# A change to a kernel

A Trainium2 kernel in raw Bass. Each change is traced through the code before it is run; then its result is given, and at the end why.

## The inputs

From the reference program:

~~~python
D_MODEL = 1024
BATCH = 1
SEQ = 512
DEPTH = 1
DEC_BATCH = 8
DEC_SEQ = 4
PAST_LEN = 2048
PAGE_SIZE = 128
HEAD_DIM = 64
N_Q_HEADS = 16
N_KV_HEADS = 2
GQA_GROUP = N_Q_HEADS // N_KV_HEADS
WINDOW = 128
ROPE_THETA = 10000.0
POOL_WIDTH = D_MODEL
POOL_WINDOWS = (2, 4, 8, 16)
N_POOL_GROUPS = len(POOL_WINDOWS)
POOL_GROUP_WIDTH = POOL_WIDTH // N_POOL_GROUPS
POOL_STATE_LEN = max(POOL_WINDOWS) - 1
N_EXPERT_GROUPS = 4
EXPERTS_PER_GROUP = 8
N_EXPERTS = N_EXPERT_GROUPS * EXPERTS_PER_GROUP
TOP_K_INNER = 2
D_EXPERT = 512
MOE_BLOCK = 128
RMS_EPS = 1e-6
Q_W = N_Q_HEADS * HEAD_DIM
KV_W = N_KV_HEADS * HEAD_DIM
OFF_K = Q_W
OFF_V = OFF_K + KV_W
OFF_U = OFF_V + KV_W
OFF_GA = OFF_U + POOL_WIDTH
OFF_GP = OFF_GA + D_MODEL
IN_W = OFF_GP + D_MODEL
kernel_name = 'hybrid_swa_sink_pool_hmoe_step'
_drawn_inputs = setup_inputs
def setup_inputs(seed: int = 0) -> dict:
    key = jax.random.key(seed)
    ks = jax.random.split(key, 24)
    L = DEPTH
    C = POOL_GROUP_WIDTH
    nrm = lambda k, shape, scale: jax.random.normal(k, shape, jnp.float32) * scale
    return {
        'x_prompt': nrm(ks[0], (BATCH, SEQ, D_MODEL), 1.0),
        'x_sample': nrm(ks[1], (DEC_BATCH, DEC_SEQ, D_MODEL), 1.0),
        'cache_k': nrm(ks[2], (L, DEC_BATCH, WINDOW, N_KV_HEADS, HEAD_DIM), 1.0),
        'cache_v': nrm(ks[3], (L, DEC_BATCH, WINDOW, N_KV_HEADS, HEAD_DIM), 1.0),
        'state_pool': nrm(ks[4], (L, DEC_BATCH, POOL_STATE_LEN, POOL_WIDTH), 1.0),
        'norm_mix_g': 1.0 + nrm(ks[5], (L, D_MODEL), 0.05),
        'w_in': nrm(ks[6], (L, D_MODEL, IN_W), D_MODEL ** -0.5),
        'q_norm_g': 1.0 + nrm(ks[7], (L, HEAD_DIM), 0.05),
        'k_norm_g': 1.0 + nrm(ks[8], (L, HEAD_DIM), 0.05),
        'attn_sinks': nrm(ks[9], (L, N_Q_HEADS), 1.0),
        'w_attn_branch': nrm(ks[10], (L, Q_W, D_MODEL), Q_W ** -0.5),
        'pool_mix_w': nrm(ks[11], (L, N_POOL_GROUPS, C, C), C ** -0.5),
        'pool_scale': 1.0 + nrm(ks[12], (L, POOL_WIDTH), 0.1),
        'w_pool_branch': nrm(ks[13], (L, POOL_WIDTH, D_MODEL), POOL_WIDTH ** -0.5),
        'w_out': nrm(ks[14], (L, D_MODEL, D_MODEL), D_MODEL ** -0.5),
        'norm_ffn_g': 1.0 + nrm(ks[15], (L, D_MODEL), 0.05),
        'w_route_group': nrm(ks[16], (L, D_MODEL, N_EXPERT_GROUPS), D_MODEL ** -0.5),
        'b_route_group': nrm(ks[17], (L, N_EXPERT_GROUPS), 0.01),
        'w_route_expert': nrm(ks[18], (L, D_MODEL, N_EXPERTS), D_MODEL ** -0.5),
        'b_route_expert': nrm(ks[19], (L, N_EXPERTS), 0.01),
        'w_expert_gate': nrm(ks[20], (L, N_EXPERTS, D_MODEL, D_EXPERT), D_MODEL ** -0.5),
        'w_expert_up': nrm(ks[21], (L, N_EXPERTS, D_MODEL, D_EXPERT), D_MODEL ** -0.5),
        'w_expert_down': nrm(ks[22], (L, N_EXPERTS, D_EXPERT, D_MODEL), D_EXPERT ** -0.5),
    }
def setup_inputs(seed=0):
    import zlib
    import numpy as np
    out = dict(_drawn_inputs(seed))
    spreads = {}
    factors = {'q_norm_g': 3.873, 'attn_sinks': 4.606, 'b_route_group': 6.363, 'b_route_expert': 5.149}
    for name, (base, spread) in spreads.items():
        noise = np.random.default_rng([zlib.crc32(name.encode()), seed]).standard_normal(out[name].shape)
        drawn = base * np.exp(spread * noise) if base else spread * noise
        out[name] = __import__('jax').numpy.asarray(drawn.astype(out[name].dtype))
    for name, factor in factors.items():
        out[name] = (out[name] * factor).astype(out[name].dtype)
    return out
~~~

## The kernel

This version passes the check below. Parts that the changes do not touch are left out, as marked.

~~~python
from contextlib import ExitStack
import numpy as np
import concourse.bass as bass
from concourse import mybir
ALU = mybir.AluOpType
ACT = mybir.ActivationFunctionType
AX_X = mybir.AxisListType.X
F32 = mybir.dt.float32
BF16 = mybir.dt.bfloat16
U32 = mybir.dt.uint32
I32 = mybir.dt.int32
P = 128
D = 1024
KD = D // P
SEQ = 512
DEC_B, DEC_S = 8, 4
DEC = DEC_B * DEC_S
T = SEQ + DEC
NT = 5
ROWS = [P, P, P, P, DEC]
HALF = T // 2
PAST_LEN = 2048
HD = 64
NKV, NI = 2, 8
# ... lines 25 to 30 left out
NG, EG = 4, 8
NE = NG * EG
DE = 512
JX, JH = D // P, DE // P
C = 64
ROWS_SORTED = 2 * T
NOV = (ROWS_SORTED - 1) // C
NOBODY = 1024
N_CHUNK = 10
BIAS = 4096
UNROLL = 10
MASKED = -1.0e30
NEVER = -3.0e38
ORDER = [4, 0, 1, 2, 3]
# ... lines 45 to 47 left out
CONST = {}
# ... lines 49 to 52 left out
    CONST[_name] = (_at, _n)
    _at += _n
NCONST = _at
NFIRST = CONST["dec_mask"][0]
def constants():
# ... lines 58 to 63 left out
    for row in range(P):
        bb, s = row // 64, row % DEC_S
# ... lines 66 to 93 left out
def above(eng, sem, value):
    if isinstance(value, int) and value <= 0:
        return
    eng.wait_ge(sem, value)
def build(nc, a, o):
    with ExitStack() as ctx:
        def sb(name, shape, dt=F32):
            return ctx.enter_context(nc.sbuf_tensor(name, shape, dt))
        def sem(name):
            return ctx.enter_context(nc.semaphore(name))
        const = sb("const", [P, NCONST])
# ... lines 105 to 113 left out
        eps = sb("eps", [P, 1])
        r_bias = sb("r_bias", [P, NG + NE])
        stat = sb("stat", [P, 3, NT])
# ... lines 117 to 123 stand in the diff
                return v
            names = "abcd"[:len(shape)]
            return v.rearrange(f"p ({' '.join(names)}) -> p {' '.join(names)}", **dict(zip(names, shape)))
        def area(at, *shape):
            n = int(np.prod(shape))
            assert at + n <= ARENA
            return split(arena[:, at:at + n], shape)
# ... lines 131 to 168 left out
        probs = [area(at, 2048) for at in (11968, 23936)]
        probsT = [area(at, 512) for at in (14016, 14528, 25984, 26496)]
        d_probs = area(23936, 4, 256)
# ... lines 172 to 200 stand in the diff
        count = sb("count", [P, NE])
        item = sb("item", [P, 2, NOV])
        item_i = sb("item_i", [P, NOV], I32)
# ... lines 204 to 206 left out
        list_i = sb("list_i", [C, NE], U32)
        list_w = sb("list_w", [C, 2, NE])
# ... lines 209 to 212 left out
        ps = ctx.enter_context(nc.psum_tensor("ps", [P, 8, 512], F32))
        def cc(name, *shape):
            at, n = CONST[name]
            return split(const[:, at:at + n], shape or (n,))
        ident = cc("ident")
        before_bf, ones_bf = (cbf[:, n * P:(n + 1) * P] for n in range(2))
# ... lines 219 to 230 left out
        const_in = sem("const_in")
        route_in = sem("route_in")
# ... lines 233 to 238 stand in the diff
        w_in = [sem(f"w_in{s}") for s in range(4)]
# ... lines 240 to 286 left out
        x2_ready = sem("x2_ready")
# ... lines 288 to 301 left out
        count_ready = sem("count_ready")
        hit_ready = sem("hit_ready")
        list_ready = sem("list_ready")
        weights_listed = sem("weights_listed")
        rows_listed = sem("rows_listed")
        dec_written = sem("dec_written")
        half_moved = [sem(f"half_moved{b}") for b in range(4)]
        last_written = sem("last_written")
        item_ready = sem("item_ready")
# ... lines 311 to 320 stand in the diff
        item_own = sem("item_own")
        xe_ready = sem("xe_ready")
# ... lines 323 to 325 left out
        gu_ready = sem("gu_ready")
        silu_ready = sem("silu_ready")
# ... lines 328 to 364 left out
        def blocks(n):
            at = entry_words(entry(n))
# ... lines 367 to 387 left out
        def take_probsT(eng, copy, k):
            eng.wait_ge(pT_ready, k + 1)
            above(eng, o_ready, turns[k][0])
            copy(probsT[k % 4], ps[:, 4 - 4 * (k % 2), :]).then_inc(pT_taken[k % 2], 1)
        at = [SCRATCH]
# ... lines 393 to 400 left out
        wide = take(2, NE)
# ... lines 402 to 405 left out
        def half_no(j, c):
            return 0 if j == 0 else (NT - 1) * c + j
        def last_half(j):
            return half_no(j, 1)
        def half_of(h):
# ... lines 411 to 436 stand in the diff
            return h if e == 0 else 3 * NE - 3 + h if e == NE - 1 else 3 * e - 1 + h
        def down_no(e):
            return 3 * NE - 1 if e == NE - 1 else min(3 * e + 4, 3 * NE - 4)
# ... lines 440 to 446 left out
        PIECES = 4
# ... lines 448 to 451 left out
        def piece(n, q):
            rows = area(CHUNK_AT[n % N_CHUNK], PIECES, 4096 // PIECES)[:, q]
            part, e = chunk_of[n]
            if part < 2:
                return rows, a["w_gu"][expert_at(e), part][:, q].rearrange("p u n -> p (u n)")
# ... lines 457 to 463 stand in the diff
        @block.sync
        def _(sp):
# ... lines 466 to 475 left out
            sp.dma_start(const[:, 0:NFIRST], a["const"][:, 0:NFIRST]).then_inc(ident_in, 16)
# ... lines 477 to 521 left out
            sp.dma_start(w_route[:, :, NG:], k_major(a["w_expert"])).then_inc(route_in, 16)
# ... lines 523 to 529 stand in the diff
                    sp.dma_start(w_up(n), a["w_gu"][expert_at(e), part]).then_inc(chunk_in[n % N_CHUNK], 16)
# ... lines 531 to 536 left out
            sp.wait_ge(out_ready, half_no(NT - 1, 0) + 1)
            load_chunk(EARLY)
            sp.wait_ge(out_ready, LAST + 1)
            load_chunk(EARLY + 1)
            sp.wait_ge(x2_ready, LAST + 1)
            sp.dma_start(half_cols(o["y"], LAST), x_half(LAST)).then_inc(last_written, 16)
            load_chunk(N_CHUNK - 1)
            for n in range(N_CHUNK, 3 * NE):
                part, e = chunk_of[n - N_CHUNK]
                if in_pieces(n):
                    for q in range(PIECES):
# ... lines 548 to 551 left out
                        rows, source = piece(n, q)
# ... lines 553 to 577 left out
        def _(pool):
# ... lines 579 to 594 left out
            pool.dma_start(o["ks"][:, WIN - DEC_S:, :], k_rows[0:DEC, 4, :]).then_inc(kv_out, 16)
            pool.dma_start(o["vs"][:, WIN - DEC_S:, :], v_rows[0:DEC, 4, :]).then_inc(kv_out, 16)
# ... lines 597 to 601 left out
            pool.tensor_copy(split(u_decT.rearrange("p k n -> p (k n)"), (KD, DEC_B, DEC_S)),
# ... lines 603 to 629 stand in the diff
                    in_=y_rows[s][0:C, :], in_offset=None, compute_op=ALU.add,
# ... lines 631 to 637 stand in the diff
                for q in range(2):
                    pool.wait_ge(y_taken[q], e + 1)
                above(pool, y_out[(e + 1) % 2], 16 * ((e + 1) // 2))
# ... lines 641 to 643 left out
            with pool.If(n_item > 0):
                pool.wait_ge(y_out[1], 16 * (NE // 2))
                with pool.Fori(0, n_item) as i:
                    pool.wait_ge(rows_listed, i + 2)
# ... lines 648 to 655 left out
        def _(act):
            def copy(out, in_):
                return act.activation(out, in_, ACT.Copy)
# ... lines 659 to 667 left out
            for n in range(3 * NT):
                u, t = n // NT, tile_of[n]
                r, s, bank = ROWS[t], n % 2, 4 + n % 4
# ... lines 671 to 684 left out
                elif u == 0:
                    act.wait_ge(zeros_set, 4)
                    for v in range(NKV):
                        rows = slice(64 + 32 * v, 96 + 32 * v)
# ... lines 689 to 827 left out
            def square(h):
                j, c = half_of(h)
                t = ORDER[j]
                act.wait_ge(x2_ready, h + 1)
# ... lines 832 to 846 left out
            def take_turned(h):
                act.wait_ge(turned, h + 1)
                above(act, logit_ready, h - 1)
                if h == 0:
# ... lines 851 to 877 stand in the diff
            def take_hidT(e, s):
                act.wait_ge(hidT_ready, e + 1)
                copy(hidT[s], split(ps[:, 4, s * JH * C:(s + 1) * JH * C], (JH, C))).then_inc(hidT_taken, 1)
            def do_silu(e, s, scale):
                act.wait_ge(gu_ready, e + 1)
                if isinstance(e, int) and e == 0:
                    act.wait_ge(weights_listed, 1)
                act.activation(silu, ps[0:C, 2 + s, :], ACT.Silu, scale=scale).then_inc(silu_ready, 1)
            def root_of(e):
                return list_w[0:C, 1, e:e + 1]
            def take_y(e, s, turn):
                act.wait_ge(dn_ready, e + 1)
# ... lines 890 to 913 stand in the diff
            act.wait_ge(item_ready, 1)
            n_item = act.value_load(n_item_i[0:1, 0:1], min_val=0, max_val=NOV)
# ... lines 916 to 922 stand in the diff
        @block.vector
        def _(dve):
            own = [0]
            def link(ins):
                own[0] += 1
                ins.then_inc(dve_own, 1)
                dve.wait_ge(dve_own, own[0])
            def over(v, n):
                return v.unsqueeze(2).to_broadcast((v.shape[0], v.shape[1], n))
            def across(v, n):
                return v.unsqueeze(1).to_broadcast((v.shape[0], n, v.shape[1]))
            tt, ts, stt = dve.tensor_tensor, dve.tensor_scalar, dve.scalar_tensor_tensor
            dve.wait_ge(g_in, 16)
            def gained(t):
                r, at = ROWS[t], t * P
                dve.wait_ge(xT_in[t], 16)
                tt(hU[:, :, at:at + r], x_cols[t], over(g_mix[:], r), ALU.mult).then_inc(hT_ready, 1)
# ... lines 940 to 969 left out
                dve.tensor_copy(before_bf, cc("before"))
# ... lines 971 to 1258 left out
            def add_out(j, c):
# ... lines 1260 to 1262 left out
                if h == 0:
                    dve.wait_ge(x_dec_in, 16)
                    for q, cols in enumerate(slice(at, at + D // 4) for at in range(0, D, D // 4)):
# ... lines 1266 to 1276 stand in the diff
                dve.wait_ge(ssq2_ready, half_no(j, 0) + 1)
                ts(half_ms[0:r, t:t + 1], ssq[0:r, 0, t:t + 1], 1.0 / D, EPS, ALU.mult, ALU.add).then_inc(half_ms_ready, 1)
# ... lines 1279 to 1283 left out
            def choice(j):
# ... lines 1285 to 1293 left out
                base = r_bias[0:r, :]
                if j > 0:
                    base = part_logits[0:r, t, :]
# ... lines 1297 to 1310 left out
                side = split(cc("side"), (EG, NG)).rearrange("p e g -> p g e")[0:r]
# ... lines 1312 to 1319 left out
                ts(g_diff[0:r, t, :], gl, gm, None, ALU.subtract)
                tt(e_diff[0:r, t:t + 1], m2, m1, ALU.subtract)
# ... lines 1322 to 1345 stand in the diff
            tt(w_route, w_route, over(g_ffn[:], NG + NE), ALU.mult).then_inc(route_scaled, 1)
# ... lines 1347 to 1350 left out
            link(dve.memset(e_diff, 0.0))
# ... lines 1352 to 1359 stand in the diff
                if j == 3:
                    hits(0)
            for j in range(1, NT):
                add_out(j, 1)
                if j == 1:
# ... lines 1365 to 1370 stand in the diff
                inverse2(j)
                if j > 1:
# ... lines 1373 to 1380 stand in the diff
                link(dve.tensor_copy(cum[0][:, NE:], v))
# ... lines 1382 to 1386 left out
            def take_x(e, s):
                dve.wait_ge(xe_ready, e + 1)
                tt(xT[s], split(ps[:, x_bank(s), :], (JX, C)), over(g_ffn[:], C), ALU.mult).then_inc(xe_taken, 1)
            def hidden(e, s, weight):
                dve.wait_ge(silu_ready, e + 1)
                stt(hid, silu, weight, ps[64:64 + C, 2 + s, :], ALU.mult, ALU.mult)\
                    .then_inc(hid_ready, 1)
            def take_y(e, s, turn):
                dve.wait_ge(dn_ready, e + 1)
                above(dve, y_out[s], 16 * turn)
                dve.sem_inc(passed, 1)
                dve.tensor_copy(y_rows[s][0:C, 0:512], ps[0:C, 6 + s, :]).then_inc(y_taken[0], 1)
            def column(table, e):
# ... lines 1400 to 1407 stand in the diff
                if not last:
# ... lines 1409 to 1415 stand in the diff
                    at[0] += n
                    return split(const[:, at[0] - n:at[0]], shape)
                more, before, base = (take(NE) for _ in range(3))
# ... lines 1419 to 1432 stand in the diff
                link(tt(sel, sel, tmp, ALU.mult))
                for c, v in enumerate((cc("expert_id"), base)):
                    link(tt(tmp, sel, across(v, NOV), ALU.mult))
                    link(dve.tensor_reduce(item[:, c, :], tmp, AX_X, ALU.add))
                link(ts(steps, cc("item"), float(C), None, ALU.mult))
                link(tt(item[:, 1, :], item[:, 1, :], steps, ALU.add))
                link(tt(tmp, sel, across(cc("side"), NOV), ALU.mult))
                link(dve.tensor_reduce(steps, tmp, AX_X, ALU.add))
                link(tt(item[:, 1, :], item[:, 1, :], steps, ALU.mult))
# ... lines 1442 to 1451 stand in the diff
            link(tt(g_share, g_share, stat[:, 2, :], ALU.mult))
            link(ts(w_second, e_exp, 1.0, None, ALU.add))
            link(dve.reciprocal(w_second, w_second))
            link(tt(w_first, g_share, w_second, ALU.mult))
            link(tt(w_second, w_first, e_exp, ALU.mult))
# ... lines 1457 to 1472 stand in the diff
            step(NE - 1, 1, NE // 2 - 1, last=True)
            take_y(NE - 1, 1, NE // 2 - 1)
            def list_item(i):
# ... lines 1476 to 1478 left out
                for c in range(2):
                    ts(item_rank[:, c, :], rank[:, c, :], chunk, None, ALU.subtract).then_inc(item_own, 1)
                    dve.wait_ge(item_own, i * N_ITEM + (c * 2 + 1))
                    tt(hit[:, c], across(cc("place"), NT), over(item_rank[:, c, :], C), ALU.is_equal).then_inc(item_own, 1)
                dve.wait_ge(item_own, i * N_ITEM + 4)
                dve.sem_inc(hit_ready, 1)
                dve.wait_ge(list_ready, i + 3)
                for c, out in enumerate((item_list_i[:, :], item_list_w[:, 0:1], item_list_w[:, 1:2])):
                    stt(item_tmp[:], cc("expert_id")[0:C, :], item[0:C, 0, bass.ds(i, 1)],
                        ps[0:C, 0, c * NE:(c + 1) * NE], ALU.is_equal, ALU.mult).then_inc(item_own, 1)
# ... lines 1489 to 1491 left out
                    ts(out, item_row[:], float(NOBODY) if c == 0 else 0.0, None, ALU.add).then_inc(item_own, 1)
                    dve.wait_ge(item_own, i * N_ITEM + (c * 3 + 7))
                stt(mark_tmp, across(cc("expert_id"), NT), item[:, 0, bass.ds(i, 1)], mark[:, :, 0:NE],
                    ALU.is_equal, ALU.mult).then_inc(item_own, 1)
                dve.wait_ge(item_own, i * N_ITEM + 14)
                dve.tensor_reduce(item_mark[:], mark_tmp, AX_X, ALU.add).then_inc(item_own, 1)
# ... lines 1498 to 1504 stand in the diff
            n_item = dve.value_load(n_item_i[0:1, 0:1], min_val=0, max_val=NOV)
# ... lines 1506 to 1512 left out
        def _(pe):
            mm, transpose = pe.matmul, pe.transpose
            def rotT(n):
# ... lines 1516 to 1521 left out
                if u == 0:
                    transpose(ps[:, n % 2, 0:r], k_rows[0:r, t, :], ident[0:r, 0:r]).then_inc(rotT_ready, 1)
# ... lines 1524 to 1533 left out
            for n in range(3 * NT):
                u, t = n // NT, tile_of[n]
                r, w, bank = ROWS[t], (256 if u == 0 else 512), 4 + n % 4
# ... lines 1537 to 1566 left out
            FACTORS = {"1": ("11", "11"), "2": ("12", "21"), "6": (1, "t2"), "7": (2, "t3"), "5": (0, "t1"),
# ... lines 1568 to 1763 left out
            def route(h):
# ... lines 1765 to 1775 left out
                at = 36 * t if c == 1 else 36 * (NT + t)
                ks = range(KD) if h == 0 else range(4 * c, 4 * c + 4)
                for k in ks:
                    rows = dec_x2T[:, k, :] if h == 0 else x2T[(h - 1) % 2][:, k % 4, :]
# ... lines 1780 to 1792 left out
            def tile_list(j):
                t = ORDER[j]
                r = ROWS[t]
                pe.wait_ge(hit_ready, j + 1)
                for c in range(2):
                    ins = mm(ps[0:C, 5, 0:NE], hit[0:r, c, t, :], pick[0:r, c, t, 0, :], start=j == 0 and c == 0,
                             stop=j == NT - 1 and c == 1)
                if j == NT - 1:
                    ins.then_inc(list_ready, 1)
# ... lines 1802 to 1804 left out
            for h in range(1, 2 * NT - 1):
# ... lines 1806 to 1812 left out
                if h == 3:
# ... lines 1814 to 1849 stand in the diff
                        r = ROWS[t]
                        ins = mm(out, hit[0:r, c, t, :], pick[0:r, c, t, first:first + n, :],
                                 start=c == 0 and t == 0, stop=c == 1 and t == NT - 1)
                ins.then_inc(list_ready, 1)
            def before_transposing(sem, value):
                pe.wait_ge(sem, value)
# ... lines 1856 to 1863 stand in the diff
                for h, used in enumerate((ga_used, gu_ready)):
                    pieces = h == 1 and isinstance(e, int) and e == NE - 1
                    if not pieces:
                        pe.wait_ge(chunk_in[(n + h) % N_CHUNK], chunk_landed(n + h) + more[h])
                    w = w_up(n + h)
                    for jj in range(JX // 2):
                        if pieces:
                            pe.wait_ge(last_up[jj], 16)
                        j = h * (JX // 2) + jj
                        mm(ps[0:C, 2 + s, :], xT[s][:, j, :], w[:, jj, 1, :], start=j == 0, stop=j == JX - 1)
                        ins = mm(ps[64:64 + C, 2 + s, :], xT[s][:, j, :], w[:, jj, 0, :], start=j == 0, stop=j == JX - 1)
                        if isinstance(e, int) and e == 0 and jj < PIECES - 1:
                            ins.then_inc(first_pieces, 1)
                    ins.then_inc(used, 1)
            def turn_hid(e, s):
                before_transposing(hid_ready, e + 1)
                rows, own = split(hid, (JH, P)), slice(0, C)
# ... lines 1881 to 1887 stand in the diff
                    pe.wait_ge(chunk_in[n % N_CHUNK], chunk_landed(n) + more)
# ... lines 1889 to 1894 stand in the diff
                        ins = mm(ps[64 * q:64 * q + C, 6 + s, :], hidT[s][:, j, :], w_down(n)[:, j, 512 * q:512 * q + 512],
# ... lines 1896 to 1920 stand in the diff
            assert not in_pieces(2 + N_CHUNK)
            pe.wait_ge(item_ready, 1)
            n_item = pe.value_load(n_item_i[0:1, 0:1], min_val=0, max_val=NOV)
            with pe.If(n_item > 0):
# ... lines 1925 to 1931 stand in the diff
                    down(i + NE, 0, 2, i * 16 + 16 * filled)
# ... lines 1933 to 1985 left out
~~~

## The check

Each version is built for the chip and then run in the instruction-level simulator with its race detector on. The run must end, and the outputs must be finite and agree with the reference within bounds. A version can fail by a data race, a semaphore race, a deadlock, NaN or inf, wrong values, a read of memory that it has not written, or a refusal by the build. The simulator fills memory that was never written with NaN and refuses most reads of bytes that still belong to an earlier tile.

## Change 1, to the kernel above

~~~diff
--- before.py
+++ after.py
@@ -117,7 +117,7 @@
         z_stat = sb("z_stat", [P, 2, 3, 8])
         a_stat = sb("a_stat", [P, 2, 4, 8])
         d_stat = sb("d_stat", [P, 4, 4])
-        ARENA = 53952
+        ARENA = 53152
         arena = sb("arena", [P, ARENA])
         def split(v, shape):
             if len(shape) == 1:
@@ -172,29 +172,31 @@
         w_out = [area(4096 * c, KD, 512) for c in range(2)]
         x_dec = const[:, CONST["cos"][0]:CONST["cos"][0] + D]
         SPLITS = 44160
-        split_rows = split(area(SPLITS, 4 * 3 * D // 2).bitcast(BF16), (4, 3, D))
-        split_dec = area(SPLITS + 4 * 3 * D // 2, D // 2).bitcast(BF16)
-        x_halves = [area(at, 512) for at in (13888, 14400, 50816, 51328)]
+        split_rows = split(area(SPLITS, 3 * 3 * D // 2).bitcast(BF16), (3, 3, D))
+        split_dec = area(SPLITS + 3 * 3 * D // 2, D // 2).bitcast(BF16)
+        last_rows = area(49280, D)
+        x_halves = [area(at, 512) for at in (13888, 14400, 50304)]
+        rest = area(50816, 512)
         pick = area(12288, 2, NT, 3, NE)
         hit = area(13248, 2, NT, C)
         w_route = area(14912, KD, NG + NE)
-        x2T = [area(51840 + 512 * c, 4, P) for c in range(2)]
-        dec_x2T = area(51840, KD, DEC)
-        SCRATCH, SCRATCH_END = 52864, 53120
-        hot = [split(area(53120 + NT * C // 2 * s, NT * C // 2).bitcast(BF16), (NT, C)) for s in range(2)]
-        mark_tmp = area(53120 + NT * C // 2, NT, NE)
-        rest = area(53440, 512)
+        x2T = [area(51328 + 512 * c, 4, P) for c in range(2)]
+        dec_x2T = area(51328, KD, DEC)
+        SCRATCH, SCRATCH_END = 52352, 52608
+        hot = split(area(52608, 2 * (NT - 1) * C // 2).bitcast(BF16), (2, NT - 1, C))
+        hot_last = area(52864, 2, C)
+        mark_tmp = area(52992, NT, NE)
         CHUNK_AT = [8192] + [19584 + 4096 * c for c in range(6)] + [0, 4096, 15488]
         EARLY = 7
-        x_picked = area(51840, 512)
-        y_rows = [area(50816, D)[64 * s:64 * s + C, :] for s in range(2)]
+        x_picked = [area(51328 + 512 * s, 512) for s in range(2)]
+        y_rows = [area(50304, D)[64 * s:64 * s + C, :] for s in range(2)]
         xT = [area(13888 + s * 512, JX, C) for s in range(2)]
         hid = silu = area(14912, DE)[0:C, :]
         hid_words = CONST["cos"][0] + NE * 8 + NOV * NE
         hidT = [area(SCRATCH, JH, C), split(const[:, hid_words:hid_words + JH * C], (JH, C))]
         part_logits = split(const[:, CONST["before"][0]:CONST["before"][0] + (NT - 1) * (NG + NE)], (NT - 1, NG + NE))
         one_hot_bf = sb("one_hot_bf", [P, NT, NE], BF16)
-        mark = sb("mark", [P, NT, NE + 1])
+        mark = sb("mark", [P, NT, NE])
         item_mark = sb("item_mark", [P, NT])
         side_hot = a_stat[:].rearrange("p s c v -> p s (c v)")
         first_place = sb("first_place", [1, NE], BF16)
@@ -233,6 +235,7 @@
         x_in = [sem(f"x_in{t}") for t in range(NT)]
         x_dec_in = sem("x_dec_in")
         half_in = [sem(f"half_in{b}") for b in range(4)]
+        last_half_in = sem("last_half_in")
         cache_in = sem("cache_in")
         state_in = sem("state_in")
         w_full = [sem(f"w_full{s}") for s in range(2)]
@@ -311,10 +314,9 @@
         chunk_in = [sem(f"chunk_in{s}") for s in range(N_CHUNK)]
         last_up = [sem(f"last_up{j}") for j in range(JX // 2)]
         last_down = [sem(f"last_down{j}") for j in range(JH)]
-        upper_ready = sem("upper_ready")
         rest_ready = sem("rest_ready")
-        middle_ready = sem("middle_ready")
-        split_ready = sem("split_ready")
+        parts_taken = sem("parts_taken")
+        lower_ready = sem("lower_ready")
         hot_ready = sem("hot_ready")
         picked = sem("picked")
         x_staged = sem("x_staged")
@@ -411,26 +413,25 @@
             return ((h - 1) % (NT - 1) + 1, (h - 1) // (NT - 1)) if h else (0, 1)
         def out_bank(h):
             return h % 4
+        LAST = 2 * NT - 2
         def x_half(h):
-            return x_halves[(h - 1) % 4]
+            return last_rows[:, h // LAST * 512:(h // LAST + 1) * 512] if h % 4 == 0 else x_halves[(h - 1) % 4]
         def half_cols(v, h):
             j, c = half_of(h)
             t = ORDER[j]
             return v[t * P:(t + 1) * P, c * 512:(c + 1) * 512]
-        LAST = 2 * NT - 2
-        def parts_upto(h):
-            return h + 2
+        SPLIT_HALVES = [h for h in range(LAST) if h == 0 or h % 4]
+        def high_words(v):
+            return v.bitcast(BF16).rearrange("p (n two) -> p two n", two=2)[:, 1, :]
         def split_parts(h):
             j, c = half_of(h)
             if h == 0:
-                own, shifted = slice(0, DEC), slice(DEC, 2 * DEC)
-                return [(x_dec[own, cols], split_dec[own, cols], rest[shifted, :], split_dec[shifted, cols],
-                         split_dec[2 * DEC:3 * DEC, cols]) for cols in (slice(0, 512), slice(512, D))]
+                own = slice(0, DEC)
+                return [(x_dec[own, cols], rest[DEC * n:DEC * (n + 1), :], split_dec[own, cols], split_dec[DEC:2 * DEC, cols],
+                         split_dec[2 * DEC:3 * DEC, cols]) for n, cols in enumerate((slice(0, 512), slice(512, D)))]
             upper, middle, lower = (split_rows[:, ORDER[j], n, c * 512:(c + 1) * 512] for n in range(3))
-            return [(x_half(h), upper, rest, middle, lower)]
-        def first_part(h):
-            return 0 if h == 0 else h + 1
-        SPLIT_PAIRS = [(t, n) for t in ORDER for n in range(3 if t < NT - 1 else 1)]
+            return [(x_half(h), rest, upper, middle, lower)]
+        SELECT = [[(0, 0)]] + [[(j, n) for n in range(3)] for j in range(1, NT - 1)] + [[(NT - 1, 0)]]
         def x_bank(s):
             return (1, 5)[s]
         def up_no(e, h):
@@ -457,7 +458,7 @@
             return rows, a["w_ed"][expert_at(e)][:, q]
         def base_written(eng):
             for b in range(4):
-                eng.wait_ge(half_moved[b], 48 if b < 3 else 32)
+                eng.wait_ge(half_moved[b], 48 if b < 3 else 16)
             eng.wait_ge(last_written, 16)
             eng.wait_ge(dec_written, 16)
         block = ctx.enter_context(nc.Block())
@@ -523,7 +524,8 @@
             sp.dma_start(g_ffn[:], a["g_ffn"]).then_inc(route_in, 16)
             sp.dma_start(x_dec[0:DEC, :], a["x"][SEQ:, :]).then_inc(x_dec_in, 16)
             for h in range(1, 5):
-                sp.dma_start(x_half(h), half_cols(a["x"], h)).then_inc(half_in[(h - 1) % 4], 16)
+                sp.dma_start(x_half(h), half_cols(a["x"], h)).then_inc(half_in[h - 1], 16)
+            sp.dma_start(x_half(LAST), half_cols(a["x"], LAST)).then_inc(last_half_in, 16)
             def load_chunk(n):
                 part, e = chunk_of[n]
                 if part < 2:
@@ -603,27 +605,18 @@
                              uT[:, :, UP + SEQ:].rearrange("p k (b u) -> p k b u", b=DEC_B)[:, :, :, UP:]).then_inc(u_dec_copied, 1)
             pool.wait_ge(u_dec_copied, 1)
             pool.dma_start(o["us_T"], u_decT).then_inc(nu_out, 16)
-            def split_half(h):
-                for p, (x, upper, left, middle, lower) in enumerate(split_parts(h), first_part(h)):
-                    pool.wait_ge(upper_ready, p + 1)
-                    above(pool, split_ready, p)
-                    pool.tensor_tensor(left, x, upper, ALU.subtract).then_inc(rest_ready, 1)
-                    pool.wait_ge(middle_ready, p + 1)
-                    pool.tensor_tensor(lower, left, middle, ALU.subtract).then_inc(split_ready, 1)
             pool.wait_ge(x2_ready, 1)
             pool.dma_start(o["y"][SEQ:, :], x_dec[0:DEC, :]).then_inc(dec_written, 16)
-            split_half(0)
             for h in range(1, LAST):
                 pool.wait_ge(x2_ready, h + 1)
                 pool.dma_start(half_cols(o["y"], h), x_half(h)).then_inc(half_moved[(h - 1) % 4], 16)
-                split_half(h)
-                if 1 < h < 6:
-                    pool.wait_ge(half_moved[(h - 2) % 4], 16)
+                if 1 < h < 5:
+                    pool.wait_ge(half_moved[h - 2], 16)
                     pool.wait_ge(turned, h)
                     pool.wait_ge(ssq2_ready, h)
-                    pool.dma_start(x_half(h + 3), half_cols(a["x"], h + 3)).then_inc(half_moved[(h + 2) % 4], 16)
-            pool.wait_ge(x2_ready, LAST + 1)
-            split_half(LAST)
+                    pool.wait_ge(parts_taken, h)
+                    pool.wait_ge(rest_ready, h)
+                    pool.dma_start(x_half(h + 3), half_cols(a["x"], h + 3)).then_inc(half_moved[h - 2], 16)
             def add_y(index, s):
                 pool.indirect_dma_start(
                     out=o["y"], out_offset=bass.IndirectOffsetOnAxis(ap=index, axis=0),
@@ -631,7 +624,7 @@
                     bounds_check=T - 1, oob_is_err=False).then_inc(y_out[s], 16)
             pool.wait_ge(dec_written, 16)
             for bb in range(4):
-                pool.wait_ge(half_moved[bb], 48 if bb < 3 else 32)
+                pool.wait_ge(half_moved[bb], 48 if bb < 3 else 16)
             pool.wait_ge(last_written, 16)
             pool.wait_ge(rows_listed, 1)
             for e in range(NE):
@@ -851,27 +844,27 @@
                     copy(dec_x2T, split(ps[:, 4, 0:KD * DEC], (KD, DEC))).then_inc(x2T_taken, 1)
                     return
                 copy(x2T[(h - 1) % 2], split(ps[:, 4, :], (4, P))).then_inc(x2T_taken, 1)
-            def take_upper(h):
+            def take_parts(h):
+                k = SPLIT_HALVES.index(h)
                 act.wait_ge(x2_ready, h + 1)
-                for x, upper, left, middle, lower in split_parts(h):
-                    copy(upper, x).then_inc(upper_ready, 1)
-            def take_middle(h):
-                for p, (x, upper, left, middle, lower) in enumerate(split_parts(h), first_part(h)):
-                    act.wait_ge(rest_ready, p + 1)
-                    copy(middle, left).then_inc(middle_ready, 1)
+                for x, left, upper, middle, lower in split_parts(h):
+                    copy(upper, high_words(x))
+                act.wait_ge(rest_ready, k + 1)
+                for x, left, upper, middle, lower in split_parts(h):
+                    ins = copy(middle, high_words(left))
+                ins.then_inc(parts_taken, 1)
             square(0)
             root2(0)
-            take_upper(0)
             take_turned(0)
-            take_middle(0)
+            take_parts(0)
             for h in range(1, LAST + 1):
                 square(h)
                 if h >= NT:
                     root2(h - NT + 1)
-                take_upper(h)
                 if h < LAST:
                     take_turned(h)
-                take_middle(h)
+                if h in SPLIT_HALVES:
+                    take_parts(h)
             act.wait_ge(choice_ready, NT)
             act.activation(g_exp, g_diff, ACT.Exp)
             act.activation(e_exp, e_diff, ACT.Exp).then_inc(gexp_ready, 1)
@@ -890,24 +883,26 @@
                 above(act, y_out[s], 16 * turn)
                 act.sem_inc(passed, 1)
                 copy(y_rows[s][0:C, 512:1024], ps[64:64 + C, 6 + s, :]).then_inc(y_taken[1], 1)
-            def stage_x(e):
+            def stage_x(e, s, bank=0):
                 act.wait_ge(picked, e + 1)
-                above(act, xe_ready, e)
-                copy(x_picked, ps[:, 0, :]).then_inc(x_staged, 1)
-            stage_x(0)
-            stage_x(1)
+                above(act, xe_ready, e - 1)
+                copy(x_picked[s], ps[:, bank, :]).then_inc(x_staged, 1)
+            stage_x(0, 0)
+            stage_x(1, 1, 3)
             do_silu(0, 0, root_of(0))
-            stage_x(2)
+            do_silu(1, 1, root_of(1))
+            take_hidT(0, 0)
+            stage_x(2, 0)
             base_written(act)
-            for e in range(1, NE):
+            take_y(0, 0, 0)
+            for e in range(2, NE):
                 s = e % 2
                 take_hidT(e - 1, 1 - s)
                 if e == NE - 1:
                     take_y(e - 1, 1 - s, (e - 1) // 2)
                 do_silu(e, s, root_of(e))
-                if e + 2 < NE:
-                    stage_x(e + 2)
-                if e < NE - 1:
+                if e + 1 < NE:
+                    stage_x(e + 1, 1 - s)
                     take_y(e - 1, 1 - s, (e - 1) // 2)
             take_hidT(NE - 1, 1)
             take_y(NE - 1, 1, NE // 2 - 1)
@@ -916,7 +911,7 @@
             with act.If(n_item > 0):
                 with act.Fori(0, n_item) as i:
                     act.wait_ge(rows_listed, i + 2)
-                    stage_x(i + NE)
+                    stage_x(i + NE, 0)
                     do_silu(i + NE, 0, item_list_w[0:C, 1:2])
                     take_hidT(i + NE, 0)
                     take_y(i + NE, 0, i + NE // 2)
@@ -1266,11 +1261,24 @@
                         ins = tt(x_dec[0:r, cols], ps[DEC * q:DEC * (q + 1), 0, 0:D // 4], x_dec[0:r, cols], ALU.add)
                 else:
                     if h < 5:
-                        dve.wait_ge(half_in[(h - 1) % 4], 16)
+                        dve.wait_ge(half_in[h - 1], 16)
+                    elif h == LAST:
+                        dve.wait_ge(last_half_in, 16)
                     else:
                         dve.wait_ge(half_moved[(h - 1) % 4], 32)
                     ins = tt(x_half(h), ps[:, out_bank(h), :], x_half(h), ALU.add)
                 ins.then_inc(x2_ready, 1)
+            def split_half(h):
+                k = SPLIT_HALVES.index(h)
+                dve.wait_ge(x2_ready, h + 1)
+                above(dve, parts_taken, k)
+                for x, left, upper, middle, lower in split_parts(h):
+                    ins = tt(left, x, high_words(x), ALU.subtract)
+                ins.then_inc(rest_ready, 1)
+                dve.wait_ge(rest_ready, k + 1)
+                for x, left, upper, middle, lower in split_parts(h):
+                    ins = tt(lower, left, high_words(left), ALU.subtract)
+                ins.then_inc(lower_ready, 1)
             def half_mean(j):
                 t = ORDER[j]
                 r = ROWS[t]
@@ -1322,24 +1330,28 @@
                 tt(one_hot_bf[0:r, t, :], side_hot[0:r, 0, :], side_hot[0:r, 1, :], ALU.add).then_inc(choice_ready, 1)
                 ts(pick[0:r, :, t, 0, :], pick[0:r, :, t, 1, :], cc("token")[0:r, t:t + 1], None, ALU.mult)
                 ts(pick[0:r, :, t, 2, :], pick[0:r, :, t, 1, :], stat[0:r, 2, t:t + 1], None, ALU.mult)
-            def hot_tile(t):
-                tt(hot[0][:, t, :], cc("place"), mark[:, t, 0:1].to_broadcast((P, C)), ALU.is_equal).then_inc(hot_ready, 1)
+            def first_hots(j):
+                out = hot[:, :, j, :] if j < NT - 1 else hot_last
+                tt(out, across(cc("place"), 2), over(mark[:, j, 0:2], C), ALU.is_equal).then_inc(hot_ready, 1)
+            def one_hots(s, marks):
+                tt(hot[:, s], across(cc("place"), NT - 1), marks[:, 0:NT - 1].to_broadcast((P, NT - 1, C)), ALU.is_equal)
+                tt(hot_last[:, s:s + 1, :], across(cc("place"), 1), marks[:, NT - 1:].to_broadcast((P, 1, C)), ALU.is_equal)\
+                    .then_inc(hot_ready, 1)
             def hot_places(e, s):
-                column = mark[:, :, e:e + 1] if isinstance(e, int) else mark[:, :, bass.ds(e, 1)]
-                above(dve, picked, e - 1)
-                tt(hot[s], across(cc("place"), NT), column.to_broadcast((P, NT, C)), ALU.is_equal).then_inc(hot_ready, 1)
+                dve.wait_ge(picked, e - 1)
+                one_hots(s, mark[:, :, e:e + 1] if isinstance(e, int) else mark[:, :, bass.ds(e, 1)])
             def hits(j):
                 t = ORDER[j]
                 r = ROWS[t]
                 dve.wait_ge(rank_ready, j + 1)
                 link(stt(wide[0:r], across(ps[0:r, 7, t * NE:(t + 1) * NE], 2), float(BIAS), pick[0:r, :, t, 1, :],
                          ALU.add, ALU.mult))
-                link(tt(mark[0:r, t, 0:NE], wide[0:r, 0], wide[0:r, 1], ALU.add))
+                link(tt(mark[0:r, j, :], wide[0:r, 0], wide[0:r, 1], ALU.add))
                 if j == 0:
                     for n in range(1, 3):
-                        ins = dve.tensor_copy(mark[n * DEC:(n + 1) * DEC, t, 0:NE], mark[0:DEC, t, 0:NE])
+                        ins = dve.tensor_copy(mark[n * DEC:(n + 1) * DEC, 0, :], mark[0:DEC, 0, :])
                     link(ins)
-                hot_tile(t)
+                first_hots(j)
                 link(dve.tensor_reduce(rank[0:r, :, t], wide[0:r], AX_X, ALU.add))
                 tt(hit[0:r, :, t, :], across(cc("place")[0:r, :], 2), over(rank[0:r, :, t], C), ALU.is_equal).then_inc(hit_ready, 1)
             dve.wait_ge(route_in, 48)
@@ -1352,8 +1364,11 @@
             add_out(0, 0)
             half_mean(0)
             inverse2(0)
+            split_half(0)
             for j in range(1, NT):
                 add_out(j, 0)
+                if j < NT - 1:
+                    split_half(half_no(j, 0))
                 half_mean(j)
                 if j == 1:
                     choice(0)
@@ -1365,6 +1380,8 @@
                     dve.wait_ge(logit_ready, NT)
                     dve.tensor_copy(part_logits, split(ps[:, 6, 36 * NT:36 * (2 * NT - 1)], (NT - 1, NG + NE))).then_inc(first_logits, 1)
                     dve.wait_ge(first_logits, 1)
+                if j < NT - 1:
+                    split_half(half_no(j, 1))
                 if j == NT - 1:
                     dve.wait_ge(turned, last_half(j) + 1)
                     dve.tensor_copy(x2T[1], split(ps[:, 4, :], (4, P))).then_inc(x2T_last, 1)
@@ -1373,8 +1390,6 @@
                     hits(j - 1)
                 choice(j)
             hits(NT - 1)
-            dve.wait_ge(list_ready, 1)
-            ts(list_i[:], ps[0:C, 5, 0:NE], float(NOBODY), None, ALU.add).then_inc(rows_listed, 1)
             def exclusive_sum(out, v, cum):
                 link(dve.memset(cum[0][:, 0:NE], 0.0))
                 link(dve.memset(cum[1][:, 0:NE], 0.0))
@@ -1400,8 +1415,8 @@
                 return table[0:C, 0, e:e + 1] if isinstance(e, int) else table[0:C, 0, bass.ds(e, 1)]
             def step(e, k, half, last=False):
                 s = k % 2
-                if not last:
-                    hot_places(e + 2, s)
+                if not last and (not isinstance(e, int) or e > 1):
+                    hot_places(e + 1, 1 - s)
                 if last:
                     take_y(e - 1, 1 - s, half - (1 - s))
                 hidden(e, s, column(list_w, e))
@@ -1409,7 +1424,7 @@
                     take_x(e + 1, 1 - s)
                 if not last and (not isinstance(e, int) or e > 0):
                     take_y(e - 1, 1 - s, half - (1 - s))
-            def list_items():
+            def item_tables():
                 at = [CONST["before"][0]]
                 def take(*shape):
                     n = int(np.prod(shape))
@@ -1419,14 +1434,22 @@
                 cums = [take(2 * NE) for _ in range(2)]
                 steps, total = take(NOV), take(1)
                 assert at[0] <= NCONST
+                return more, before, base, cums, steps, total
+            def first_items():
+                more, before, base, cums, steps, total = item_tables()
+                dve.wait_ge(count_ready, 1)
+                link(tt(count[:], ps[:, 7, 256:256 + NE], cc("side"), ALU.mult))
                 edges_at = CONST["cos"][0]
                 edges = split(const[:, edges_at:edges_at + NE * 8], (NE, 8))
-                sel = area(13248, NOV, NE)
-                tmp = split(const[:, edges_at + NE * 8:edges_at + NE * 8 + NOV * NE], (NOV, NE))
                 link(tt(edges, over(count[:], 8), across(cc("chunk_edge"), NE), ALU.is_gt))
                 link(dve.tensor_reduce(more, edges, AX_X, ALU.add))
                 exclusive_sum(before, more, cums)
                 link(ts(base, before, -float(C), float(C), ALU.mult, ALU.add))
+            def last_items():
+                more, before, base, cums, steps, total = item_tables()
+                tmp_at = CONST["cos"][0] + NE * 8
+                sel = area(13248, NOV, NE)
+                tmp = split(const[:, tmp_at:tmp_at + NOV * NE], (NOV, NE))
                 link(tt(sel, over(cc("item"), NE), across(before, NOV), ALU.is_ge))
                 link(tt(before, before, more, ALU.add))
                 link(tt(tmp, over(cc("item"), NE), across(before, NOV), ALU.is_lt))
@@ -1442,10 +1465,10 @@
                 link(dve.tensor_copy(item_i[:], item[:, 0, :]))
                 link(dve.tensor_reduce(total, more, AX_X, ALU.add))
                 dve.tensor_copy(n_item_i[:], total).then_inc(item_ready, 1)
-            for b in range(2):
-                dve.wait_ge(half_moved[b], 48)
+            dve.wait_ge(half_moved[0], 48)
             take_x(0, 0)
-            hot_places(1, 1)
+            dve.wait_ge(list_ready, 1)
+            ts(list_i[:], ps[0:C, 5, 0:NE], float(NOBODY), None, ALU.add).then_inc(rows_listed, 1)
             dve.wait_ge(gexp_ready, 1)
             link(dve.tensor_reduce(g_share, g_exp, AX_X, ALU.add))
             link(dve.reciprocal(g_share, g_share))
@@ -1457,16 +1480,23 @@
             for c, w in enumerate((w_first, w_second)):
                 ins = tt(pick[:, c, :, 1, :], pick[:, c, :, 1, :], over(w, NE), ALU.mult)
             ins.then_inc(hit_ready, 1)
+            hot_places(2, 0)
+            dve.wait_ge(half_moved[1], 48)
+            take_x(1, 1)
             dve.wait_ge(list_ready, 2)
             dve.tensor_copy(list_w[:], split(ps[0:C, 4, 0:2 * NE], (2, NE))).then_inc(weights_listed, 1)
             dve.wait_ge(weights_listed, 1)
-            dve.wait_ge(count_ready, 1)
-            link(tt(count[:], ps[:, 7, 256:256 + NE], cc("side"), ALU.mult))
+            hidden(0, 0, column(list_w, 0))
+            hidden(1, 1, column(list_w, 1))
+            take_x(2, 0)
             base_written(dve)
-            step(0, 0, 0)
-            list_items()
-            for k in range(1, 1 + UNROLL):
+            take_y(0, 0, 0)
+            for k in range(2, 1 + UNROLL):
                 step(k, k, k // 2)
+                if k == 3:
+                    first_items()
+                if k == 4:
+                    last_items()
             with dve.Fori(1, STEPS) as it:
                 for k in range(1, 1 + UNROLL):
                     step(it * UNROLL + k, k, it * (UNROLL // 2) + k // 2)
@@ -1498,7 +1528,7 @@
                 dve.wait_ge(item_own, i * N_ITEM + 15)
                 ts(item_mark[:], item_mark[:], chunk, None, ALU.subtract).then_inc(item_own, 1)
                 dve.wait_ge(item_own, i * N_ITEM + 16)
-                tt(hot[0], across(cc("place"), NT), over(item_mark[:], C), ALU.is_equal).then_inc(hot_ready, 1)
+                one_hots(0, item_mark[:].unsqueeze(2))
                 dve.sem_inc(rows_listed, 1)
             N_ITEM = 16
             dve.wait_ge(item_ready, 1)
@@ -1814,36 +1844,35 @@
                     tile_ranks(0)
                 if h in (5, 7, 8):
                     tile_list({5: 0, 7: 1, 8: 2}[h])
-            def select(s, pairs):
-                for i in pairs:
-                    t, n = SPLIT_PAIRS[i]
-                    r = P if t < NT - 1 else 3 * DEC
-                    rows = split_rows[:, t, n, :] if t < NT - 1 else split_dec
-                    for c in range(2):
-                        ins = mm(ps[64 * c:64 * c + C, 0, :], hot[s][0:r, t, :], rows[0:r, c * 512:(c + 1) * 512],
-                                 start=i == 0, stop=i == len(SPLIT_PAIRS) - 1)
+            def select(s, js, bank=0):
+                for j in js:
+                    t = ORDER[j]
+                    for j, n in SELECT[j]:
+                        r = 3 * DEC if j == 0 else P
+                        rows = split_dec if j == 0 else split_rows[:, t, n, :] if j < NT - 1 else last_rows
+                        places = hot[:, s, j, :] if j < NT - 1 else hot_last[:, s, :]
+                        for c in range(2):
+                            ins = mm(ps[64 * c:64 * c + C, bank, :], places[0:r], rows[0:r, c * 512:(c + 1) * 512],
+                                     start=j == 0, stop=j == NT - 1)
                 return ins
-            def select_rows(e, s, more=0):
-                pe.wait_ge(hot_ready, e + NT + more)
+            def select_rows(e, s):
+                pe.wait_ge(hot_ready, e + NT - 1)
                 pe.wait_ge(x_staged, e)
-                select(s, range(len(SPLIT_PAIRS))).then_inc(picked, 1)
+                select(s, range(NT)).then_inc(picked, 1)
             turn(2 * NT - 2)
             tile_ranks(NT - 2)
             route(2 * NT - 2)
             tile_list(NT - 2)
             pe.wait_ge(hot_ready, NT - 1)
-            pe.wait_ge(split_ready, parts_upto(LAST - 1))
+            pe.wait_ge(parts_taken, len(SPLIT_HALVES))
+            pe.wait_ge(lower_ready, len(SPLIT_HALVES))
             pe.wait_ge(ssq2_ready, LAST + 1)
-            select(0, range(len(SPLIT_PAIRS) - 3))
+            select(0, range(NT - 1))
+            select(1, range(NT - 2), 3)
             tile_ranks(NT - 1)
             pe.wait_ge(hot_ready, NT)
-            pe.wait_ge(split_ready, parts_upto(LAST))
-            select(0, range(len(SPLIT_PAIRS) - 3, len(SPLIT_PAIRS))).then_inc(picked, 1)
-            tile_list(NT - 1)
-            for t in range(NT):
-                r = ROWS[t]
-                ins = mm(ps[:, 7, 256:256 + NE], ones_bf[0:r, :], one_hot_bf[0:r, t, :], start=t == 0, stop=t == NT - 1)
-            ins.then_inc(count_ready, 1)
+            select(0, (NT - 1,)).then_inc(picked, 1)
+            select(1, (NT - 2,), 3)
             def list_rows(out, first, n):
                 for c in range(2):
                     for t in range(NT):
@@ -1856,8 +1885,9 @@
                 pe.sem_inc(passed, 1)
             def turn_x(e, s):
                 before_transposing(x_staged, e + 1)
+                rows = x_picked[s]
                 for j in range(JX // 2):
-                    ins = transpose(split(ps[:, x_bank(s), :], (2, JX // 2, C))[:, :, j, :], x_picked[:, j * P:(j + 1) * P], ident)
+                    ins = transpose(split(ps[:, x_bank(s), :], (2, JX // 2, C))[:, :, j, :], rows[:, j * P:(j + 1) * P], ident)
                 ins.then_inc(xe_ready, 1)
             def gate_up(e, s, n, more):
                 pe.wait_ge(xe_taken, e + 1)
@@ -1881,7 +1911,7 @@
                 for j in range(JH):
                     ins = transpose(ps[:, 4, (s * JH + j) * C:(s * JH + j + 1) * C], rows[:, j, :], ident[own, own])
                 ins.then_inc(hidT_ready, 1)
-            def down(e, s, n, more):
+            def down(e, s, n, more, between=None):
                 pieces = isinstance(e, int) and e == NE - 1
                 pe.wait_ge(hidT_taken, e + 1)
                 if not pieces:
@@ -1889,6 +1919,8 @@
                 for q in range(2):
                     above(pe, y_taken[q], e - 1)
                 for j in range(JH):
+                    if between is not None and j == JH // 2:
+                        turn_x(between, between % 2)
                     if pieces:
                         pe.wait_ge(last_down[j], 16)
                     for q in range(2):
@@ -1896,25 +1928,30 @@
                                  start=j == 0, stop=j == JH - 1)
                 ins.then_inc(dn_ready, 1)
             turn_x(0, 0)
+            select(1, (NT - 1,), 3).then_inc(picked, 1)
+            tile_list(NT - 1)
             gate_up(0, 0, up_no(0, 0), (0, 0))
-            select_rows(1, 1)
+            pe.wait_ge(rows_listed, 1)
+            turn_x(1, 1)
             pe.wait_ge(hit_ready, NT + 1)
             list_rows(ps[0:C, 4, 0:2 * NE], 1, 2)
-            pe.wait_ge(rows_listed, 1)
-            turn_x(1, 1)
+            gate_up(1, 1, up_no(1, 0), (0, 0))
+            turn_hid(0, 0)
             select_rows(2, 0)
-            for e in range(1, NE):
+            for t in range(NT):
+                r = ROWS[t]
+                ins = mm(ps[:, 7, 256:256 + NE], ones_bf[0:r, :], one_hot_bf[0:r, t, :], start=t == 0, stop=t == NT - 1)
+            ins.then_inc(count_ready, 1)
+            down(0, 0, down_no(0), 0, 2)
+            for e in range(2, NE):
                 s = e % 2
-                if e + 1 < NE:
-                    turn_x(e + 1, 1 - s)
                 turn_hid(e - 1, 1 - s)
                 if e == NE - 1:
                     down(e - 1, 1 - s, down_no(e - 1), 0)
                 gate_up(e, s, up_no(e, 0), (0, 0))
-                if e + 2 < NE:
-                    select_rows(e + 2, s)
                 if e < NE - 1:
-                    down(e - 1, 1 - s, down_no(e - 1), 0)
+                    select_rows(e + 1, 1 - s)
+                    down(e - 1, 1 - s, down_no(e - 1), 0, e + 1)
             turn_hid(NE - 1, 1)
             down(NE - 1, 1, down_no(NE - 1), 0)
             filled = -(-3 * NE // N_CHUNK)
@@ -1925,7 +1962,7 @@
                 with pe.Fori(0, n_item) as i:
                     pe.wait_ge(hit_ready, i + (NT + 2))
                     list_rows(ps[0:C, 0, 0:3 * NE], 0, 3)
-                    select_rows(i + NE, 0, 1)
+                    select_rows(i + NE, 0)
                     turn_x(i + NE, 0)
                     gate_up(i + NE, 0, 0, [i * 16 + 16 * (filled + PIECES - 1)] * 2)
                     turn_hid(i + NE, 0)
~~~

### Trace

1. Hunks in diff order.
 - Arena shrinks to 53152. `split_rows` holds three tiles; `last_rows`, `rest`, `x2T`, `hot`, `hot_last`, `mark_tmp`, two `x_picked` and `y_rows` move; `mark` loses a column.
 - Semaphores: `last_half_in`, `parts_taken` and `lower_ready` are new; `upper_ready`, `middle_ready` and `split_ready` go.
 - `x_half`, `split_parts`, `SPLIT_HALVES` and `SELECT` are rewritten; `half_moved[3]` now ends at 16.
 - Sync loads half 8 early. Pool loses the subtracts and reloads halves 5 to 7.
 - Scalar gets `take_parts`; its expert prologue becomes `do_silu(0)`, `do_silu(1)`, `take_hidT(0)`, `stage_x(2)`, `take_y(0)`.
 - Vector gets `split_half`, `first_hots`, `one_hots`, a split item table and a prologue with `hidden(0)`, `hidden(1)`.
 - Tensor gets a new `select`, expert 1 selected into bank 3, a new prologue, and `turn_x` inside `down`.

2. Space, in words per partition. `split_rows` covers 44160 to 48768, `split_dec` to 49280, `last_rows` to 50304, the third half to 50816, `rest` to 51328, `x2T` to 52352, scratch to 52608, `hot` (2·4·64/2 = 256) to 52864, `hot_last` to 52992, `mark_tmp` (160) to 53152. That equals ARENA. The last chunk of the six ends at 19584 + 6·4096 = 44160. Everything fits, 3200 bytes per partition smaller than before.

3. Do the half slots and their counts agree? h=1,2,3 use slots 0,1,2, and h=5,6,7 reuse them. h=4 is `last_rows[:, 0:512]` and h=8 is `last_rows[:, 512:1024]`, both of tile 3. Slot 0 gets store 1, load 5 and store 5, which is 48; slot 3 gets store 4 only, which is 16. Both wait lists say the same. The load at Pool trip h waits for `half_moved[h - 2]` 16, `turned` h, `ssq2_ready` h, `parts_taken` h and `rest_ready` h. For h=2 these cover half 1's store, transpose, square, high-word copy and subtract. That reuse closes.

4. Is `rest` reused safely? Vector writes `left` after `above(dve, parts_taken, k)`, so Scalar's middle copy of the previous half has finished. Vector's own lower subtract of the previous half precedes the `add_out` whose increment `split_half` waits for (`x2_ready` h + 1), and the new read of `left` waits for `rest_ready` k + 1. Scalar's middle copy waits for the same value. Half 0 writes upper, middle and lower to `split_dec` partitions 0–31, 32–63 and 64–95. Both Vector inputs start in one quadrant. Taking the high 16 bits truncates, and the subtractions are exact. Nothing is open here.

5. Does the shadowed `j` in `select` break the loop? `SELECT[j]` is evaluated once before the rebinding, and the pairs carry the same j. For j=0 there is one pair (start), for j=1..3 three pairs each, for j=4 one fp32 pair (stop). Expert 1's group goes to bank 3 as j = 0..2, then 3, then 4. `start` fires only on j=0, for both partition halves, which are different quadrants. Bank 3's earlier use, half 7, was read before `ssq2_ready` 9 could be reached. The bank is read by `stage_x(1, 1, 3)` before `turn_x(1, 1)` passes `x_staged` 2, and `gate_up(1, 1)` follows that. This is in order.

6. Are the hot counts met? Five `first_hots` bring `hot_ready` to 5, and `hot_places(2, 0)` makes 6, the value `select_rows(2, 0)` wants (2 + 4). It overwrites `hot[:, 0]` after `picked` 1. `hot_places(3, 1)` waits for `picked` 2, and `hot_places(10, 0)` waits for `picked` 9. These values hold.

7. Can the prologue deadlock? Vector's `take_x(0)` needs `xe_ready` 1, which comes from `turn_x(0)` after `stage_x(0)`. `rows_listed` needs `list_ready` 1 from `tile_list(NT - 1)`, placed before `gate_up(0)`. `turn_x(1)` needs `rows_listed` 1, which also frees bank 5. `take_x(1)` then allows `gate_up(1)`; `list_ready` 2 precedes it on the tensor queue and leads to `weights_listed`, on which `do_silu(0)` waits. No cycle appears.

8. Who owns the gated-product buffer across experts 0 and 1? The line is `hid = silu = area(14912, DE)[0:C, :]`: one buffer for both experts and both names. Scalar's printed order is `do_silu(0, 0, root_of(0))`, `do_silu(1, 1, root_of(1))`, `take_hidT(0, 0)`. `do_silu(1)` waits only for `act.wait_ge(gu_ready, e + 1)`, that is 2; the `weights_listed` wait is for e == 0. It then writes `silu`.

9. Who reads that buffer for expert 0? Vector's `hidden(0)` waits for `silu_ready` 1, reads `silu` and writes `hid` over it. Tensor's `turn_hid(0, 0)` waits for `hid_ready` 1 and transposes `hid`. On the tensor queue it stands after `gate_up(1, 1, ...)`, whose last matmul raises `gu_ready` to 2. The very increment that releases Scalar's second write comes before the transposes that read expert 0's data.

10. Is there another order? Before the change Scalar ran `take_hidT(0)`, which waits for `hidT_ready` 1, ahead of `do_silu(1)`, so the transposes had finished. The diff puts that wait after the write. `gu_ready` 2 implies neither `hid_ready` 1 nor `hidT_ready` 1: `gate_up` has waits on `xe_taken` and the chunks only, and `xe_taken` 2 comes from `take_x(1, 1)`, before `hidden(0)` on Vector. The silu write of expert 1 is therefore unordered with both `hidden(0)` and `turn_hid(0)`.

11. Does Vector make a second case? `hidden(1, 1, ...)` waits for `silu_ready` 2 alone and writes `hid`, while `turn_hid(0)` may still be reading. The Trainium skill's architecture overview states that engines run in parallel and that only semaphores order them, so FIFO order on Scalar or Vector does not hold the tensor reads.

12. The steady loop keeps `take_hidT(e - 1)` before `do_silu(e)`, so expert 2 onward is ordered. `hidT[1]` in the const area is written after `base_written(act)`, and `first_items` runs after `base_written(dve)`. Whether partitions 96–127 of `mark[:, 0]` are initialised rests on lines left out, so it carries little weight.

13. Weighing: the unordered accesses to words 14912–15423 are met on every schedule, at the first two experts, with Scalar released exactly when Tensor goes on to the transposes. Wrong values could follow, but the race detector meets the overlap first. Forecast: a data race in SBUF on `hid`/`silu`.

Verdict before the run: it fails with a data race (chance of passing: 4 in 100).

### Result

The version failed with a data race.

~~~text
RaceCondition: Single-core race (core 0)
WRITE(arena) without proper synchronization with prior op READ(arena) which is PE instruction #1387, but this WRITE is only synchronized with PE instructions through #1386.
Prior Instruction I-5912 :  PE Matmult out=[dt.float32@ps_set+2048:[[4096, 128], [1, 64]]] in=[dt.float32@const_set:[[1729, 64], [1, 64]], dt.float32@arena_set+14912:[[53152, 64], [1, 128]]] start_tensor_calc=True stop_tensor_calc=True is_transpose=True tile_size=(64, 128) tile_position=(0, 0) 
Current Instruction I-1478 : ACT Activation wait:S[gu_ready]>=2 out=[dt.float32@arena_set+14912:[[53152, 64], [1, 512]]] in=[dt.float32@ps_set+1536:[[4096, 64], [1, 512]], 0, dt.float32@list_w_set+33:[[64, 64], [1, 1]], 0] func=ActivationFunctionType.Silu  update:S[silu_ready]++1
~~~

## Trying a fix

Steps 8 to 10 found this fault: the write is expert 1's Silu, released by `gu_ready` >= 2, and PE #1387 is a transpose of `turn_hid(0, 0)` reading word 14912. Scalar needs `take_hidT(0, 0)` first. Likewise `first_items` reads bank 7's count after `down(1, 1)` has overwritten it.

~~~diff
--- before.py
+++ after.py
@@ -891,6 +891,6 @@
             stage_x(1, 1, 3)
             do_silu(0, 0, root_of(0))
+            take_hidT(0, 0)
             do_silu(1, 1, root_of(1))
-            take_hidT(0, 0)
             stage_x(2, 0)
             base_written(act)
@@ -1438,6 +1438,4 @@
             def first_items():
                 more, before, base, cums, steps, total = item_tables()
-                dve.wait_ge(count_ready, 1)
-                link(tt(count[:], ps[:, 7, 256:256 + NE], cc("side"), ALU.mult))
                 edges_at = CONST["cos"][0]
                 edges = split(const[:, edges_at:edges_at + NE * 8], (NE, 8))
@@ -1491,4 +1489,6 @@
             take_x(2, 0)
             base_written(dve)
+            dve.wait_ge(count_ready, 1)
+            link(tt(count[:], ps[:, 7, 256:256 + NE], cc("side"), ALU.mult))
             take_y(0, 0, 0)
             for k in range(2, 1 + UNROLL):
~~~

`hidT_ready` 1 now precedes the second Silu; its producers `gate_up(1, 1)` and `hidden(0)` need nothing later on Scalar, so no cycle forms. The count is read before `hot_places(3, 1)` raises `hot_ready` to 7, which `select_rows(3, 1)` awaits ahead of `down(1, 1)`. `count_ready` comes before `down(0)`, so that wait ends. Left-out code and the later item path remain the risk; a pass is more likely than not. Chance of passing: 82 in 100.

The patched version passed the check.

The run confirms that the patched version passes the check. Neither version was run on a chip. The first hunk cures the named race and gives up the overlap of expert 1's Silu with expert 0's `hidden(0)` and transposes. The count hunks give up part of the deferral: the rest of `first_items()` stays after step 3. No run tested them alone, so the bank 7 fault rests on the code.

## Why change 1 failed

Engines run in parallel, and only semaphores order them, as the Trainium skill's architecture overview says. A buffer's next writer must therefore wait for its last reader. Before the change, Scalar's `take_hidT(0, 0)` gave the Silu buffer that wait. A chip could be harmed too, since expert 1's values can replace expert 0's before they are transposed (not run).

The second fault has the same rule for a PSUM bank: a side result has to be read before a product that overwrites it is written. The counts lie in bank 7, columns 256 to 287, and the product of `down(1, 1)` fills the bank. Before the change Vector read them ahead of `base_written(dve)` and `step(0, 0, 0)`; the change moved that read behind step 3, which `take_y(1, ...)` of step 2 precedes.

The trace in hindsight. The trace's forecast was right. Step 10 decided it; steps 8 and 9 hold and supply the shared buffer and the queue order. The trace missed one fault: step 12 checks `first_items` only against `base_written(dve)`, not against expert 1's down product in bank 7. The unordered pairs it added, `do_silu(1)` with `hidden(0)` and `hidden(1)` with `turn_hid(0)`, follow from the code but are not in the message; the patched version has neither. Its doubt about partitions 96–127 of `mark` rests on left-out lines; the patched version leaves that code unchanged, so the check raised no objection there.

To carry over. When a software-pipelined prologue is reordered, check for each buffer shared by two experts, and each PSUM bank that still holds a side result, that the next writer to overwrite it waits for the last reader and not merely for its own input.
